# A change to a kernel

A Trainium2 kernel in Tile. Each change is traced through the code before it is run; then its result is given, and at the end why.

## The inputs

From the reference program:

~~~python
D_MODEL = 2048
BATCH = 1
SEQ = 512
DEPTH = 2
GRID_W = 64
HEAD_DIM = 128
N_Q_HEADS = 8
N_KV_HEADS = 2
ATTN_W = N_Q_HEADS * HEAD_DIM
KV_W = N_KV_HEADS * HEAD_DIM
CONV_W = D_MODEL // 4
CONV_K = 3
SGU_GROUPS = 4
SGU_GC = 128
SGU_W = SGU_GROUPS * SGU_GC
CHUNK = 128
Q_BLOCK = 128
MIX_W = ATTN_W + CONV_W + SGU_W
ROPE_THETA = 10000.0
AXIS_ROT = HEAD_DIM // 2
EPS = 1e-6
IN_SPLITS = (ATTN_W, KV_W, KV_W, ATTN_W,
             CONV_W, CONV_W, CONV_W, CONV_W,
             SGU_W, SGU_W, SGU_W)
IN_W = 2 * ATTN_W + 2 * KV_W + 4 * CONV_W + 3 * SGU_W
kernel_name = "hybrid_parallel_attn_conv_sgu_encoder"
_drawn_inputs = setup_inputs
def setup_inputs(seed: int = 0) -> dict:
    key = jax.random.key(seed)
    ks = jax.random.split(key, 12)
    def nrm(k, shape, scale):
        return jax.random.normal(k, shape, jnp.float32) * scale
    return {
        "x": nrm(ks[0], (BATCH, SEQ, D_MODEL), 1.0),
        "norm_w": 1.0 + nrm(ks[1], (DEPTH, D_MODEL), 0.02),
        "w_in": nrm(ks[2], (DEPTH, D_MODEL, IN_W), D_MODEL ** -0.5),
        "q_norm_w": 1.0 + nrm(ks[3], (DEPTH, HEAD_DIM), 0.02),
        "k_norm_w": 1.0 + nrm(ks[4], (DEPTH, HEAD_DIM), 0.02),
        "conv_w": nrm(ks[5], (DEPTH, CONV_W, CONV_K), CONV_K ** -0.5),
        "sgu_norm_w": 1.0 + nrm(ks[6], (DEPTH, SGU_W), 0.02),
        "sgu_w": nrm(ks[7], (DEPTH, SGU_GROUPS, CHUNK, CHUNK), CHUNK ** -0.5),
        "sgu_b": 1.0 + nrm(ks[8], (DEPTH, SGU_GROUPS, CHUNK), 0.01),
        "branch_norm_w": 1.0 + nrm(ks[9], (DEPTH, MIX_W), 0.02),
        "w_out": nrm(ks[10], (DEPTH, MIX_W, D_MODEL), MIX_W ** -0.5),
        "final_norm_w": 1.0 + nrm(ks[11], (D_MODEL,), 0.02),
    }
def setup_inputs(seed=0):
    import zlib
    import numpy as np
    out = dict(_drawn_inputs(seed))
    spreads = {}
    factors = {'q_norm_w': 6.098,
     'k_norm_w': 6.151,
     'sgu_norm_w': 8.0,
     'sgu_b': 8.0,
     'branch_norm_w': 3.604,
     'final_norm_w': 2.906}
    for name, (base, spread) in spreads.items():
        noise = np.random.default_rng([zlib.crc32(name.encode()), seed]).standard_normal(out[name].shape)
        drawn = base * np.exp(spread * noise) if base else spread * noise
        out[name] = __import__('jax').numpy.asarray(drawn.astype(out[name].dtype))
    for name, factor in factors.items():
        out[name] = (out[name] * factor).astype(out[name].dtype)
    return out
~~~

## The kernel

This version passes the check below.

~~~python
from contextlib import ExitStack
import concourse.bass as bass
import concourse.tile as tile
from concourse import mybir
from concourse.masks import make_identity
from concourse._compat import with_exitstack
F32 = mybir.dt.float32
F32R = mybir.dt.float32r
AF = mybir.ActivationFunctionType
ALU = mybir.AluOpType
AX = mybir.AxisListType
P = 128
D = 2048
S = 512
L = 2
KT = D // P
ST = S // P
HD = 128
NQ = 8
NKV = 2
EPS = 1e-6
SCALE = HD ** -0.5
def f32(ap):
    return ap.bitcast(F32)
@with_exitstack
def trunk_kernel(ctx: ExitStack, tc: tile.TileContext, xT, win, wout, wcols, convw, qkw, sgun,
                 sguwT, sgub, fcol, rope, out):
    nc = tc.nc
    MS = bass.MemoryType.PSUM
    const = ctx.enter_context(tc.tile_pool(name="const", bufs=1))
    res = ctx.enter_context(tc.tile_pool(name="res", bufs=1))
    wp = ctx.enter_context(tc.tile_pool(name="wp", bufs=3))
    big = ctx.enter_context(tc.tile_pool(name="big", bufs=1))
    tp = ctx.enter_context(tc.tile_pool(name="tp", bufs=7))
    lay = ctx.enter_context(tc.tile_pool(name="lay", bufs=1))
    sm = ctx.enter_context(tc.tile_pool(name="sm", bufs=8))
    pacc = ctx.enter_context(tc.tile_pool(name="pacc", bufs=4, space=MS))
    pps = ctx.enter_context(tc.tile_pool(name="pps", bufs=4, space=MS))
    uid = [0]
    def nm(s):
        uid[0] += 1
        return f"{s}_{uid[0]}"
    def T(shape=None, dtype=F32):
        return tp.tile([P, S] if shape is None else shape, dtype, tag="t", name=nm("t"))
    def small(n):
        return sm.tile([P, 4], F32, tag="s", name=nm("s"))[:, :n]
    def psum():
        return pps.tile([P, S], F32, tag="ps", name=nm("ps"))
    def load_pair(src):
        raw = wp.tile([P, 2, S], F32, tag="wr", name=nm("wr"))
        nc.sync.dma_start(out=raw, in_=src)
        return raw
    ident = const.tile([P, P], F32, name="ident")
    make_identity(nc, ident)
    ones = const.tile([P, P], F32, name="ones")
    nc.vector.memset(ones, 1.0)
    negh = const.tile([P, 4], F32, name="negh")
    nc.vector.memset(negh, -0.5)
    cs = const.tile([P, 2, ST, HD], F32, name="cs")
    def split(H, Lo, src):
        nc.scalar.copy(H, src)
        nc.vector.tensor_tensor(out=Lo, in0=src, in1=f32(H), op=ALU.subtract)
    def rstd(src, n, inv):
        v = small(n)
        nc.vector.tensor_scalar(out=v, in0=src, scalar1=inv, scalar2=EPS, op0=ALU.mult, op1=ALU.add)
        r = small(n)
        nc.gpsimd.tensor_tensor(out=r, in0=v, in1=negh[:, :n], op=ALU.pow)
        return r
    def token_rstd(Sq, inv, name):
        pc = psum()
        for st in range(ST):
            nc.tensor.matmul(pc[:, st:st + 1], Sq[:, st * P:(st + 1) * P], ones[:, 0:1],
                             start=True, stop=True)
        r = lay.tile([P, ST], F32, tag="rc", name=nm("rc"), bufs=2)
        v = small(ST)
        nc.vector.tensor_scalar(out=v, in0=pc[:, :ST], scalar1=inv, scalar2=EPS, op0=ALU.mult, op1=ALU.add)
        nc.gpsimd.tensor_tensor(out=r, in0=v, in1=negh[:, :ST], op=ALU.pow)
        return r
    def broadcast_rows(r, tag):
        pb = psum()
        for st in range(ST):
            dg = lay.tile([P, P], F32, tag="dg", name=nm("dg"), bufs=2)
            nc.vector.tensor_scalar(out=dg, in0=ident, scalar1=r[:, st:st + 1], scalar2=None, op0=ALU.mult)
            nc.tensor.matmul(pb[:, st * P:(st + 1) * P], ones, dg, start=True, stop=True)
        R = lay.tile([P, S], F32, tag=tag, name=nm(tag))
        nc.scalar.copy(R, pb)
        return R
    class Squares:
        def __init__(self):
            self.t = lay.tile([P, S], F32, tag="sq", name=nm("sq"), bufs=2)
            self.first = True
        def add(self, src):
            if self.first:
                nc.scalar.activation(self.t, src, AF.Square)
                self.first = False
            else:
                q = T()
                nc.scalar.activation(q, src, AF.Square)
                nc.vector.tensor_tensor(out=self.t, in0=self.t, in1=q, op=ALU.add)
    xH = [res.tile([P, S], F32R, tag=f"x{k}", name=f"xH{k}", bufs=2) for k in range(KT)]
    xL = [res.tile([P, S], F32R, tag=f"x{k}", name=f"xL{k}", bufs=2) for k in range(KT)]
    def product(src, cols, Hs, Ls, feature_major, before=None):
        acc = [pacc.tile([P, S], F32, tag="acc", name=nm("acc")) for _ in range(4)]
        for kp in range(KT // 2):
            if before is not None:
                before(kp)
            raw = load_pair(src[kp])
            for j in range(2):
                k = 2 * kp + j
                wH = wp.tile([P, S], F32R, tag="wH", name=nm("wH"))
                wL = wp.tile([P, S], F32R, tag="wL", name=nm("wL"))
                c = cols[:, k:k + 1]
                nc.scalar.activation(wH, raw[:, j], AF.Copy, scale=c)
                nc.vector.scalar_tensor_tensor(out=wL, in0=raw[:, j], scalar=c, in1=f32(wH),
                                               op0=ALU.mult, op1=ALU.subtract)
                for e in range(4):
                    es = slice(e * P, (e + 1) * P)
                    if feature_major:
                        trip = ((wH[:, es], Hs[k]), (wH[:, es], Ls[k]), (wL[:, es], Hs[k]))
                    else:
                        trip = ((Hs[k][:, es], wH), (Hs[k][:, es], wL), (Ls[k][:, es], wH))
                    for i, (a, b) in enumerate(trip):
                        nc.tensor.matmul(acc[e], a, b, start=(k == 0 and i == 0),
                                         stop=(k == KT - 1 and i == 2))
        return acc
    sqx = Squares()
    def load_x(kp):
        raw = load_pair(xT[kp])
        for j in range(2):
            k = 2 * kp + j
            split(xH[k], xL[k], raw[:, j])
            sqx.add(raw[:, j])
    for l in range(L):
        wc = lay.tile([P, 2, KT], F32, tag="wc", name=nm("wc"), bufs=2)
        nc.scalar.dma_start(out=wc, in_=wcols[l])
        if l == 0:
            acc = product(win[l, 0], wc[:, 0], xH, xL, False, before=load_x)
        else:
            acc = product(win[l, 0], wc[:, 0], xH, xL, False)
        if l == 0:
            nc.scalar.dma_start(out=cs, in_=rope)
        qw = lay.tile([P, 2, HD], F32, tag="qw", name=nm("qw"))
        nc.scalar.dma_start(out=qw, in_=qkw[l].partition_broadcast(P))
        cw = lay.tile([P, 4, 3], F32, tag="cw", name=nm("cw"))
        nc.scalar.dma_start(out=cw, in_=convw[l])
        sn = lay.tile([P, 4], F32, tag="sn", name=nm("sn"))
        nc.scalar.dma_start(out=sn, in_=sgun[l])
        sb = lay.tile([P, 4, P], F32, tag="sb", name=nm("sb"))
        nc.scalar.dma_start(out=sb, in_=sgub[l].partition_broadcast(P))
        swr = T()
        nc.scalar.dma_start(out=swr, in_=sguwT[l])
        swH = lay.tile([P, S], F32R, tag="swH", name=nm("swH"))
        swL = lay.tile([P, S], F32R, tag="swL", name=nm("swL"))
        split(swH, swL, swr)
        rx = token_rstd(sqx.t, 1.0 / D, "x")
        Rx = broadcast_rows(rx, "Rx")
        def rope_rows(ps, st, nh, w):
            n = nh * HD
            q = big.tile([P, S], F32, tag="qr", name=nm("qr"), bufs=4)
            qv = q[:, :n]
            nc.scalar.activation(qv, ps[:, :n], AF.Copy, scale=rx[:, st:st + 1])
            t2 = T()
            nc.scalar.activation(t2[:, :n], qv, AF.Square)
            ss = small(nh)
            nc.vector.tensor_reduce(out=ss, in_=t2[:, :n].rearrange("p (h d) -> p h d", d=HD),
                                    axis=AX.X, op=ALU.add)
            rq = rstd(ss, nh, 1.0 / HD)
            t1 = T()
            for h in range(nh):
                hs = slice(h * HD, (h + 1) * HD)
                nc.vector.scalar_tensor_tensor(out=t1[:, hs], in0=q[:, hs], scalar=rq[:, h:h + 1], in1=w,
                                               op0=ALU.mult, op1=ALU.mult)
            n5 = t1[:, :n].rearrange("p (h a b c) -> p h a b c", a=2, b=2, c=32)
            t5 = t2[:, :n].rearrange("p (h a b c) -> p h a b c", a=2, b=2, c=32)
            s5 = cs[:, 1, st].rearrange("p (a b c) -> p a b c", a=2, b=2)
            for b in range(2):
                nc.vector.tensor_tensor(
                    out=t5[:, :, :, b], in0=n5[:, :, :, 1 - b],
                    in1=s5[:, :, b].unsqueeze(1).broadcast_to([P, nh, 2, 32]), op=ALU.mult)
            n3 = t1[:, :n].rearrange("p (h d) -> p h d", d=HD)
            nc.vector.tensor_tensor(out=n3, in0=n3, in1=cs[:, 0, st].unsqueeze(1).broadcast_to([P, nh, HD]),
                                    op=ALU.mult)
            nc.vector.tensor_tensor(out=qv, in0=t1[:, :n], in1=t2[:, :n], op=ALU.add)
            return q
        def transposed(rows, h, tag, bufs):
            tr = psum()
            for st in range(ST):
                nc.tensor.transpose(tr[:, st * P:(st + 1) * P], rows[st][:, h * HD:(h + 1) * HD], ident)
            H = big.tile([P, S], F32R, tag=tag, name=nm(tag), bufs=bufs)
            Lo = big.tile([P, S], F32R, tag=tag, name=nm(tag), bufs=bufs)
            split(H, Lo, tr)
            return H, Lo
        krows, vt = [], []
        for st in range(ST):
            krows.append(rope_rows(acc[st], st, NKV, qw[:, 1]))
            v = T()
            nc.scalar.activation(v[:, :256], acc[st][:, 256:], AF.Copy, scale=rx[:, st:st + 1])
            vt.append(v)
        kT = [transposed(krows, h, "kv", 8) for h in range(NKV)]
        vH = [big.tile([P, 2, 256], F32R, tag="kv", name=nm("vH"), bufs=8) for _ in range(2)]
        vL = [big.tile([P, 2, 256], F32R, tag="kv", name=nm("vL"), bufs=8) for _ in range(2)]
        for st in range(ST):
            split(vH[st // 2][:, st % 2], vL[st // 2][:, st % 2], vt[st][:, :256])
        sqa = Squares()
        oat = []
        def attend(h, qT):
            kh = h // (NQ // NKV)
            pH = big.tile([P, ST, S], F32R, tag="mA", name=nm("pH"), bufs=4)
            pL = big.tile([P, ST, S], F32R, tag="mA", name=nm("pL"), bufs=4)
            qH, qL = qT
            kH, kL = kT[kh]
            for st in range(ST):
                ss = slice(st * P, (st + 1) * P)
                sc = psum()
                nc.tensor.matmul(sc, qH[:, ss], kH, start=True, stop=False)
                nc.tensor.matmul(sc, qH[:, ss], kL, start=False, stop=False)
                nc.tensor.matmul(sc, qL[:, ss], kH, start=False, stop=True)
                mx = small(1)
                nc.vector.tensor_reduce(out=mx, in_=sc, axis=AX.X, op=ALU.max)
                nm_ = small(1)
                nc.vector.tensor_scalar(out=nm_, in0=mx, scalar1=-SCALE, scalar2=None, op0=ALU.mult)
                p = T()
                su = small(1)
                nc.scalar.activation(p, sc, AF.Exp, scale=SCALE, bias=nm_, accum_out=su)
                rs = small(1)
                nc.vector.reciprocal(rs, su)
                nc.vector.tensor_scalar(out=p, in0=p, scalar1=rs, scalar2=None, op0=ALU.mult)
                tr = psum()
                for t in range(ST):
                    nc.tensor.transpose(tr[:, t * P:(t + 1) * P], p[:, t * P:(t + 1) * P], ident)
                trv = tr.rearrange("p (t s) -> p t s", t=ST)
                split(pH[:, :, ss], pL[:, :, ss], trv)
            po = psum()
            ds_ = slice(kh * HD, (kh + 1) * HD)
            for t in range(ST):
                a, b = vH[t // 2][:, t % 2, ds_], vL[t // 2][:, t % 2, ds_]
                nc.tensor.matmul(po, a, pH[:, t], start=(t == 0), stop=False)
                nc.tensor.matmul(po, a, pL[:, t], start=False, stop=False)
                nc.tensor.matmul(po, b, pH[:, t], start=False, stop=(t == ST - 1))
            o = big.tile([P, S], F32, tag="q", name=nm("o"), bufs=16)
            nc.scalar.copy(o, po)
            sqa.add(o)
            oat.append(o)
        def qblock(b):
            acc = product(win[l, 1 + b], wc[:, 0], xH, xL, False)
            rows = [rope_rows(acc[st], st, 4, qw[:, 0]) for st in range(ST)]
            return [transposed(rows, h, "q", 16) for h in range(4)]
        q0 = qblock(0)
        for h in range(4):
            attend(h, q0[h])
        q1 = qblock(1)
        for h in range(4):
            attend(4 + h, q1[h])
        def gate(ps, o):
            g = T()
            nc.vector.tensor_tensor(out=g, in0=ps, in1=Rx, op=ALU.mult)
            nc.scalar.activation(g, g, AF.Silu)
            nc.vector.tensor_tensor(out=o, in0=o, in1=g, op=ALU.mult)
        mH, mL = [None] * KT, [None] * KT
        def finish(sq, inv, os, first, dst):
            r = token_rstd(sq.t, inv, "b")
            R = broadcast_rows(r, "Rb")
            for i, o in enumerate(os):
                nc.vector.tensor_tensor(out=o, in0=o, in1=R, op=ALU.mult)
                h_, l_ = dst(i)
                split(h_, l_, o)
                mH[first + i], mL[first + i] = h_, l_
        sqc = Squares()
        oc = []
        for j in range(4):
            acc = product(win[l, 5 + j], wc[:, 0], xH, xL, True)
            ev = [T() for _ in range(2)]
            hp = tp.tile([P, S + 2], F32, tag="hp", name=nm("hp"), bufs=1)
            nc.vector.memset(hp[:, 0:1], 0.0)
            nc.vector.memset(hp[:, S + 1:S + 2], 0.0)
            nc.vector.tensor_tensor(out=ev[0], in0=acc[0], in1=Rx, op=ALU.mult)
            nc.vector.tensor_tensor(out=hp[:, 1:S + 1], in0=acc[1], in1=Rx, op=ALU.mult)
            nc.vector.tensor_tensor(out=ev[1], in0=acc[2], in1=Rx, op=ALU.mult)
            g = T()
            nc.vector.tensor_tensor(out=g, in0=acc[3], in1=Rx, op=ALU.mult)
            nc.vector.tensor_tensor(out=hp[:, 1:S + 1], in0=hp[:, 1:S + 1], in1=ev[0], op=ALU.mult)
            y = ev[0]
            nc.scalar.activation(y, hp[:, 0:S], AF.Copy, scale=cw[:, j, 0:1])
            nc.vector.scalar_tensor_tensor(out=y, in0=hp[:, 1:S + 1], scalar=cw[:, j, 1:2], in1=y,
                                           op0=ALU.mult, op1=ALU.add)
            nc.vector.scalar_tensor_tensor(out=y, in0=hp[:, 2:S + 2], scalar=cw[:, j, 2:3], in1=y,
                                           op0=ALU.mult, op1=ALU.add)
            o = big.tile([P, S], F32, tag="o", name=nm("o"), bufs=4)
            nc.vector.tensor_tensor(out=o, in0=y, in1=ev[1], op=ALU.mult)
            sqc.add(o)
            nc.scalar.activation(g, g, AF.Silu)
            nc.vector.tensor_tensor(out=o, in0=o, in1=g, op=ALU.mult)
            oc.append(o)
        for b in range(2):
            acc = product(win[l, 3 + b], wc[:, 0], xH, xL, True)
            for e in range(4):
                gate(acc[e], oat[4 * b + e])
        mA = [big.tile([P, ST, S], F32R, tag="mA", name=nm("mA"), bufs=4) for _ in range(4)]
        finish(sqa, 1.0 / 1024, oat, 0, lambda i: (mA[i // 4][:, i % 4], mA[2 + i // 4][:, i % 4]))
        finish(sqc, 1.0 / 512, oc, 8,
               lambda i: tuple(big.tile([P, S], F32R, tag="q", name=nm("mc"), bufs=16) for _ in range(2)))
        acc = product(win[l, 9], wc[:, 0], xH, xL, False)
        vn = []
        for st in range(ST):
            gv = T()
            nc.scalar.activation(gv, acc[st], AF.Gelu, scale=rx[:, st:st + 1])
            sq = T()
            nc.scalar.activation(sq, gv, AF.Square)
            ss = small(4)
            nc.vector.tensor_reduce(out=ss, in_=sq.rearrange("p (g c) -> p g c", c=P), axis=AX.X, op=ALU.add)
            rg = rstd(ss, 4, 1.0 / P)
            gv3 = gv.rearrange("p (g c) -> p g c", c=P)
            nc.vector.tensor_tensor(out=gv3, in0=gv3, in1=rg.unsqueeze(2).broadcast_to([P, 4, P]), op=ALU.mult)
            vh = big.tile([P, S], F32R, tag="kv", name=nm("vh"), bufs=8)
            vl = big.tile([P, S], F32R, tag="kv", name=nm("vl"), bufs=8)
            split(vh, vl, gv)
            vn.append((vh, vl))
        sg = []
        for g in range(4):
            gs = slice(g * P, (g + 1) * P)
            ps = psum()
            for st in range(ST):
                ns = slice(st * P, (st + 1) * P)
                vh, vl = vn[st]
                nc.tensor.matmul(ps[:, ns], vh[:, gs], swH[:, gs], start=True, stop=False)
                nc.tensor.matmul(ps[:, ns], vh[:, gs], swL[:, gs], start=False, stop=False)
                nc.tensor.matmul(ps[:, ns], vl[:, gs], swH[:, gs], start=False, stop=True)
            o = big.tile([P, S], F32, tag="o", name=nm("o"), bufs=4)
            nc.vector.scalar_tensor_tensor(out=o.rearrange("p (n q) -> p n q", q=P),
                                           in0=ps.rearrange("p (n q) -> p n q", q=P), scalar=sn[:, g:g + 1],
                                           in1=sb[:, g].unsqueeze(1).broadcast_to([P, ST, P]),
                                           op0=ALU.mult, op1=ALU.add)
            sg.append(o)
        sqs = Squares()
        for b in range(2):
            acc = product(win[l, 10 + b], wc[:, 0], xH, xL, True)
            us = []
            for e in range(4):
                u = T()
                nc.vector.tensor_tensor(out=u, in0=acc[e], in1=Rx, op=ALU.mult)
                us.append(u)
            for i in range(2):
                nc.scalar.activation(us[i], us[i], AF.Gelu)
                o = sg[2 * b + i]
                nc.vector.tensor_tensor(out=o, in0=o, in1=us[i], op=ALU.mult)
                sqs.add(o)
            for i in range(2):
                nc.scalar.activation(us[2 + i], us[2 + i], AF.Silu)
                o = sg[2 * b + i]
                nc.vector.tensor_tensor(out=o, in0=o, in1=us[2 + i], op=ALU.mult)
        finish(sqs, 1.0 / 512, sg, 12,
               lambda i: tuple(big.tile([P, S], F32R, tag="q", name=nm("ms"), bufs=16) for _ in range(2)))
        sqx = Squares()
        xf = []
        last = l == L - 1
        if last:
            fc = lay.tile([P, KT], F32, tag="fc", name=nm("fc"))
            nc.scalar.dma_start(out=fc, in_=fcol)
        for b in range(4):
            acc = product(wout[l, b], wc[:, 1], mH, mL, True)
            for e in range(4):
                d = 4 * b + e
                if not last:
                    t = T()
                elif b == 0:
                    t = big.tile([P, S], F32, tag="o", name=nm("xf"), bufs=4)
                elif b == 3:
                    t = big.tile([P, S], F32, tag="kv", name=nm("xf"), bufs=8)
                else:
                    t = res.tile([P, S], F32, tag=f"x{e}", name=nm("xf"), bufs=2)
                u = T()
                nc.vector.tensor_tensor(out=u, in0=acc[e], in1=f32(xL[d]), op=ALU.add)
                nc.vector.tensor_tensor(out=t, in0=u, in1=f32(xH[d]), op=ALU.add)
                sqx.add(t)
                if not last:
                    split(xH[d], xL[d], t)
                else:
                    nc.scalar.activation(t, t, AF.Copy, scale=fc[:, d:d + 1])
                    xf.append(t)
    rx = token_rstd(sqx.t, 1.0 / D, "f")
    R = broadcast_rows(rx, "Rx")
    for d in range(KT):
        o = T()
        nc.vector.tensor_tensor(out=o, in0=xf[d], in1=R, op=ALU.mult)
        nc.sync.dma_start(out=out[d], in_=o)
def _columns():
    q, k, v, ga, ci, cb, cc, gc, su, sv, gs = 0, 1024, 1280, 1536, 2560, 3072, 3584, 4096, 4608, 5120, 5632
    blocks = [[k, k + 128, v, v + 128]]
    blocks += [[q + 512 * b + 128 * i for i in range(4)] for b in range(2)]
    blocks += [[ga + 512 * b + 128 * i for i in range(4)] for b in range(2)]
    blocks += [[c + 128 * j for c in (ci, cc, cb, gc)] for j in range(4)]
    blocks += [[sv + 128 * i for i in range(4)]]
    blocks += [[su + 256 * b, su + 256 * b + 128, gs + 256 * b, gs + 256 * b + 128] for b in range(2)]
    return blocks
def kernel(**inputs):
    import numpy as np
    import concourse.bacc as _bacc
    import concourse.tile as _tile
    from concourse.bass_utils import run_bass_kernel_spmd as _run
    a = {n: np.asarray(v) for n, v in inputs.items()}
    def retile(w, blocks):
        cols = np.concatenate([np.arange(c, c + P) for b in blocks for c in b])
        w = w[:, :, cols].reshape(L, KT // 2, 2, P, len(blocks), S)
        return np.ascontiguousarray(w.transpose(0, 4, 1, 3, 2, 5))
    pos = np.arange(S)
    inv_freq = np.float32(10000.0) ** (-np.arange(0, 64, 2, dtype=np.float32) / np.float32(64))
    ang = np.stack([pos // 64, pos % 64], -1).astype(np.float32)[:, :, None] * inv_freq
    ang = np.broadcast_to(ang[:, :, None, :], (S, 2, 2, 32)).astype(np.float32)
    sign = np.array([-1.0, 1.0], np.float32)[None, None, :, None]
    rope = np.stack([np.cos(ang).reshape(S, HD), (np.sin(ang) * sign).reshape(S, HD)])
    rope = rope.reshape(2, ST, P, HD).transpose(2, 0, 1, 3).astype(np.float32)
    arr = {
        "xT": a["x"].reshape(S, D).T.reshape(KT // 2, 2, P, S).transpose(0, 2, 1, 3),
        "win": retile(a["w_in"], _columns()),
        "wout": retile(a["w_out"], [[512 * b + 128 * i for i in range(4)] for b in range(4)]),
        "wcols": np.stack([a["norm_w"], a["branch_norm_w"]], 1).reshape(L, 2, KT, P).transpose(0, 3, 1, 2),
        "convw": a["conv_w"].reshape(L, 4, P, 3).transpose(0, 2, 1, 3),
        "qkw": np.stack([a["q_norm_w"], a["k_norm_w"]], 1),
        "sgun": a["sgu_norm_w"].reshape(L, 4, P).transpose(0, 2, 1),
        "sguwT": a["sgu_w"].transpose(0, 3, 1, 2).reshape(L, P, S),
        "sgub": a["sgu_b"],
        "fcol": a["final_norm_w"].reshape(KT, P).T,
        "rope": rope,
    }
    arr = {n: np.ascontiguousarray(v) for n, v in arr.items()}
    nc = _bacc.Bacc("TRN2", target_bir_lowering=False, num_devices=1, dynamic_dma_scratch_size=1024)
    args = [nc.dram_tensor(f"in_{n}", v.shape, F32, kind="ExternalInput").ap() for n, v in arr.items()]
    args.append(nc.dram_tensor("out_y", (KT, P, S), F32, kind="ExternalOutput").ap())
    with _tile.TileContext(nc) as tc:
        trunk_kernel(tc, *args)
    r = _run(nc, [{f"in_{n}": v for n, v in arr.items()}], core_ids=[0])
    y = r.results[0]["out_y"].reshape(D, S).T
    return np.ascontiguousarray(y).reshape(1, S, D)
~~~

## The check

Each version is built for the chip and then run in the instruction-level simulator with its race detector on. The run must end, and the outputs must be finite and agree with the reference within bounds. A version can fail by a data race, a semaphore race, a deadlock, NaN or inf, wrong values, a read of memory that it has not written, or a refusal by the build. The simulator fills memory that was never written with NaN and refuses most reads of bytes that still belong to an earlier tile. Tile gives a tile its slot at its first write; tiles of one tag take their slots in the order in which the code first writes them, while other ready work may be reordered; a deadlock over slots is found when the kernel is built.

## Change 1, to the kernel above

~~~diff
--- before.py
+++ after.py
@@ -31,21 +31,29 @@
     res = ctx.enter_context(tc.tile_pool(name="res", bufs=1))
     wp = ctx.enter_context(tc.tile_pool(name="wp", bufs=3))
     big = ctx.enter_context(tc.tile_pool(name="big", bufs=1))
-    tp = ctx.enter_context(tc.tile_pool(name="tp", bufs=7))
+    tp = ctx.enter_context(tc.tile_pool(name="tp", bufs=1))
     lay = ctx.enter_context(tc.tile_pool(name="lay", bufs=1))
-    sm = ctx.enter_context(tc.tile_pool(name="sm", bufs=8))
-    pacc = ctx.enter_context(tc.tile_pool(name="pacc", bufs=4, space=MS))
-    pps = ctx.enter_context(tc.tile_pool(name="pps", bufs=4, space=MS))
+    sm = ctx.enter_context(tc.tile_pool(name="sm", bufs=12))
+    pps = ctx.enter_context(tc.tile_pool(name="pps", bufs=1, space=MS))
     uid = [0]
     def nm(s):
         uid[0] += 1
         return f"{s}_{uid[0]}"
-    def T(shape=None, dtype=F32):
-        return tp.tile([P, S] if shape is None else shape, dtype, tag="t", name=nm("t"))
-    def small(n):
-        return sm.tile([P, 4], F32, tag="s", name=nm("s"))[:, :n]
-    def psum():
-        return pps.tile([P, S], F32, tag="ps", name=nm("ps"))
+    T_BUFS = {"t": 4, "qr": 4, "p": 3}
+    P_BUFS = {"acc": 4, "sc": 2, "tr": 1, "ps": 1}
+    def T(tag="t"):
+        return tp.tile([P, S], F32, tag=tag, name=nm(tag), bufs=T_BUFS[tag])
+    def small(n, tag="s"):
+        return sm.tile([P, 4], F32, tag=tag, name=nm(tag))[:, :n]
+    def psum(tag="ps"):
+        return pps.tile([P, S], F32, tag=tag, name=nm(tag), bufs=P_BUFS[tag])
+    banks = {"seq": ["acc"] * 4, "at": 0}
+    def accumulators():
+        got = []
+        for _ in range(4):
+            got.append(psum(banks["seq"][banks["at"] % len(banks["seq"])]))
+            banks["at"] += 1
+        return got
     def load_pair(src):
         raw = wp.tile([P, 2, S], F32, tag="wr", name=nm("wr"))
         nc.sync.dma_start(out=raw, in_=src)
@@ -86,7 +94,8 @@
         nc.scalar.copy(R, pb)
         return R
     class Squares:
-        def __init__(self):
+        def __init__(self, tag="t"):
+            self.tag = tag
             self.t = lay.tile([P, S], F32, tag="sq", name=nm("sq"), bufs=2)
             self.first = True
         def add(self, src):
@@ -94,13 +103,13 @@
                 nc.scalar.activation(self.t, src, AF.Square)
                 self.first = False
             else:
-                q = T()
+                q = T(self.tag)
                 nc.scalar.activation(q, src, AF.Square)
                 nc.vector.tensor_tensor(out=self.t, in0=self.t, in1=q, op=ALU.add)
     xH = [res.tile([P, S], F32R, tag=f"x{k}", name=f"xH{k}", bufs=2) for k in range(KT)]
     xL = [res.tile([P, S], F32R, tag=f"x{k}", name=f"xL{k}", bufs=2) for k in range(KT)]
     def product(src, cols, Hs, Ls, feature_major, before=None):
-        acc = [pacc.tile([P, S], F32, tag="acc", name=nm("acc")) for _ in range(4)]
+        acc = accumulators()
         for kp in range(KT // 2):
             if before is not None:
                 before(kp)
@@ -131,6 +140,7 @@
             split(xH[k], xL[k], raw[:, j])
             sqx.add(raw[:, j])
     for l in range(L):
+        banks.update(seq=["acc"] * 4, at=0)
         wc = lay.tile([P, 2, KT], F32, tag="wc", name=nm("wc"), bufs=2)
         nc.scalar.dma_start(out=wc, in_=wcols[l])
         if l == 0:
@@ -156,7 +166,7 @@
         Rx = broadcast_rows(rx, "Rx")
         def rope_rows(ps, st, nh, w):
             n = nh * HD
-            q = big.tile([P, S], F32, tag="qr", name=nm("qr"), bufs=4)
+            q = T("qr")
             qv = q[:, :n]
             nc.scalar.activation(qv, ps[:, :n], AF.Copy, scale=rx[:, st:st + 1])
             t2 = T()
@@ -183,7 +193,7 @@
             nc.vector.tensor_tensor(out=qv, in0=t1[:, :n], in1=t2[:, :n], op=ALU.add)
             return q
         def transposed(rows, h, tag, bufs):
-            tr = psum()
+            tr = psum("tr")
             for st in range(ST):
                 nc.tensor.transpose(tr[:, st * P:(st + 1) * P], rows[st][:, h * HD:(h + 1) * HD], ident)
             H = big.tile([P, S], F32R, tag=tag, name=nm(tag), bufs=bufs)
@@ -201,7 +211,7 @@
         vL = [big.tile([P, 2, 256], F32R, tag="kv", name=nm("vL"), bufs=8) for _ in range(2)]
         for st in range(ST):
             split(vH[st // 2][:, st % 2], vL[st // 2][:, st % 2], vt[st][:, :256])
-        sqa = Squares()
+        sqa = Squares("p")
         oat = []
         def attend(h, qT):
             kh = h // (NQ // NKV)
@@ -211,21 +221,21 @@
             kH, kL = kT[kh]
             for st in range(ST):
                 ss = slice(st * P, (st + 1) * P)
-                sc = psum()
+                sc = psum("sc")
                 nc.tensor.matmul(sc, qH[:, ss], kH, start=True, stop=False)
                 nc.tensor.matmul(sc, qH[:, ss], kL, start=False, stop=False)
                 nc.tensor.matmul(sc, qL[:, ss], kH, start=False, stop=True)
-                mx = small(1)
+                mx = small(1, "sa")
                 nc.vector.tensor_reduce(out=mx, in_=sc, axis=AX.X, op=ALU.max)
-                nm_ = small(1)
+                nm_ = small(1, "sa")
                 nc.vector.tensor_scalar(out=nm_, in0=mx, scalar1=-SCALE, scalar2=None, op0=ALU.mult)
-                p = T()
-                su = small(1)
+                p = T("p")
+                su = small(1, "sa")
                 nc.scalar.activation(p, sc, AF.Exp, scale=SCALE, bias=nm_, accum_out=su)
-                rs = small(1)
+                rs = small(1, "sa")
                 nc.vector.reciprocal(rs, su)
                 nc.vector.tensor_scalar(out=p, in0=p, scalar1=rs, scalar2=None, op0=ALU.mult)
-                tr = psum()
+                tr = psum("tr")
                 for t in range(ST):
                     nc.tensor.transpose(tr[:, t * P:(t + 1) * P], p[:, t * P:(t + 1) * P], ident)
                 trv = tr.rearrange("p (t s) -> p t s", t=ST)
@@ -237,14 +247,14 @@
                 nc.tensor.matmul(po, a, pH[:, t], start=(t == 0), stop=False)
                 nc.tensor.matmul(po, a, pL[:, t], start=False, stop=False)
                 nc.tensor.matmul(po, b, pH[:, t], start=False, stop=(t == ST - 1))
-            o = big.tile([P, S], F32, tag="q", name=nm("o"), bufs=16)
+            o = big.tile([P, S], F32, tag="qa", name=nm("o"), bufs=8)
             nc.scalar.copy(o, po)
             sqa.add(o)
             oat.append(o)
         def qblock(b):
             acc = product(win[l, 1 + b], wc[:, 0], xH, xL, False)
             rows = [rope_rows(acc[st], st, 4, qw[:, 0]) for st in range(ST)]
-            return [transposed(rows, h, "q", 16) for h in range(4)]
+            return [transposed(rows, h, "qa" if b == 0 else "qb", 8) for h in range(4)]
         q0 = qblock(0)
         for h in range(4):
             attend(h, q0[h])
@@ -252,7 +262,7 @@
         for h in range(4):
             attend(4 + h, q1[h])
         def gate(ps, o):
-            g = T()
+            g = T("qr")
             nc.vector.tensor_tensor(out=g, in0=ps, in1=Rx, op=ALU.mult)
             nc.scalar.activation(g, g, AF.Silu)
             nc.vector.tensor_tensor(out=o, in0=o, in1=g, op=ALU.mult)
@@ -269,14 +279,14 @@
         oc = []
         for j in range(4):
             acc = product(win[l, 5 + j], wc[:, 0], xH, xL, True)
-            ev = [T() for _ in range(2)]
+            ev = [T("qr") for _ in range(2)]
             hp = tp.tile([P, S + 2], F32, tag="hp", name=nm("hp"), bufs=1)
             nc.vector.memset(hp[:, 0:1], 0.0)
             nc.vector.memset(hp[:, S + 1:S + 2], 0.0)
             nc.vector.tensor_tensor(out=ev[0], in0=acc[0], in1=Rx, op=ALU.mult)
             nc.vector.tensor_tensor(out=hp[:, 1:S + 1], in0=acc[1], in1=Rx, op=ALU.mult)
             nc.vector.tensor_tensor(out=ev[1], in0=acc[2], in1=Rx, op=ALU.mult)
-            g = T()
+            g = T("qr")
             nc.vector.tensor_tensor(out=g, in0=acc[3], in1=Rx, op=ALU.mult)
             nc.vector.tensor_tensor(out=hp[:, 1:S + 1], in0=hp[:, 1:S + 1], in1=ev[0], op=ALU.mult)
             y = ev[0]
@@ -291,6 +301,7 @@
             nc.scalar.activation(g, g, AF.Silu)
             nc.vector.tensor_tensor(out=o, in0=o, in1=g, op=ALU.mult)
             oc.append(o)
+        banks.update(seq=["acc"] * 4 + ["sc"] * 2, at=0)
         for b in range(2):
             acc = product(win[l, 3 + b], wc[:, 0], xH, xL, True)
             for e in range(4):
@@ -298,11 +309,11 @@
         mA = [big.tile([P, ST, S], F32R, tag="mA", name=nm("mA"), bufs=4) for _ in range(4)]
         finish(sqa, 1.0 / 1024, oat, 0, lambda i: (mA[i // 4][:, i % 4], mA[2 + i // 4][:, i % 4]))
         finish(sqc, 1.0 / 512, oc, 8,
-               lambda i: tuple(big.tile([P, S], F32R, tag="q", name=nm("mc"), bufs=16) for _ in range(2)))
+               lambda i: tuple(big.tile([P, S], F32R, tag="qb", name=nm("mc"), bufs=8) for _ in range(2)))
         acc = product(win[l, 9], wc[:, 0], xH, xL, False)
         vn = []
         for st in range(ST):
-            gv = T()
+            gv = T("qr")
             nc.scalar.activation(gv, acc[st], AF.Gelu, scale=rx[:, st:st + 1])
             sq = T()
             nc.scalar.activation(sq, gv, AF.Square)
@@ -318,7 +329,7 @@
         sg = []
         for g in range(4):
             gs = slice(g * P, (g + 1) * P)
-            ps = psum()
+            ps = psum("tr")
             for st in range(ST):
                 ns = slice(st * P, (st + 1) * P)
                 vh, vl = vn[st]
@@ -336,7 +347,7 @@
             acc = product(win[l, 10 + b], wc[:, 0], xH, xL, True)
             us = []
             for e in range(4):
-                u = T()
+                u = T("qr")
                 nc.vector.tensor_tensor(out=u, in0=acc[e], in1=Rx, op=ALU.mult)
                 us.append(u)
             for i in range(2):
@@ -349,7 +360,7 @@
                 o = sg[2 * b + i]
                 nc.vector.tensor_tensor(out=o, in0=o, in1=us[2 + i], op=ALU.mult)
         finish(sqs, 1.0 / 512, sg, 12,
-               lambda i: tuple(big.tile([P, S], F32R, tag="q", name=nm("ms"), bufs=16) for _ in range(2)))
+               lambda i: tuple(big.tile([P, S], F32R, tag="qa", name=nm("ms"), bufs=8) for _ in range(2)))
         sqx = Squares()
         xf = []
         last = l == L - 1
~~~

### Trace

1. The hunks, in order.
- Pools: `tp` and `pps` default to bufs=1, `sm` goes to 12, `pacc` is removed. `T` takes tags t (4 slots), qr (4), p (3). `psum` takes acc (4), sc (2), tr (1), ps (1). `accumulators()` draws four tiles from `banks["seq"]`.
- `Squares` takes a tag for its temporary.
- `product` calls `accumulators()`.
- The layer start resets the sequence to four acc.
- `rope_rows`: `q` moves from `big` to `T("qr")`.
- `transposed`: `tr` uses PSUM tag tr.
- `sqa = Squares("p")`.
- `attend`: `sc` on tag sc, scalars on sa, `p` on p, `tr` on tr, `o` on qa (8 slots).
- `qblock`: block 0 on qa, block 1 on qb, 8 slots each.
- `gate` and the conv loop: `g` and `ev` on qr.
- Before the gate products the sequence becomes four acc plus two sc.
- `mc` on qb, `gv` on qr, SGU `ps` on tr, `u` on qr, `ms` on qa.

2. PSUM space. Each tile is [128, 512] fp32, 2048 bytes per partition, one bank. 4+2+1+1 = 8 banks, which the Trainium skill's page "PSUM — Partial Sum Buffer" gives as the number per partition. It fits exactly.

3. SBUF space, per partition. Before: t 7×2048 + big qr 4×2048 = 22528 bytes. After: t 4, qr 4, p 3 = 11×2048 = 22528 bytes. Tag q 16×2048 becomes qa 8 + qb 8, again 32768 bytes. The scalars go from 8 tiles of 16 bytes to 24 (s and sa, 12 each), a growth of 256 bytes before padding. The growth is small, so no total is formed.

4. Tag t falls from 7 slots to 4. How many t tiles must be live together? Before the key loop, `sqx.add` temporaries are released after their add, and `swr` after `split(swH, swL, swr)`. The key loop follows:

`krows.append(rope_rows(acc[st], st, NKV, qw[:, 1]))`
`v = T()`
`nc.scalar.activation(v[:, :256], acc[st][:, 256:], AF.Copy, scale=rx[:, st:st + 1])`
`vt.append(v)`

In `rope_rows`, `t2 = T()` and `t1 = T()` keep the default tag t. Both are read by one instruction:

`nc.vector.tensor_tensor(out=qv, in0=t1[:, :n], in1=t2[:, :n], op=ALU.add)`

First writes on tag t, in code order: t2, t1, v for each `st`.
- st=0: t2, t1 live (2), released after the add; v0 stays.
- st=1: v0, t2, t1 (3); then v0, v1 stay.
- st=2: v0, v1, t2, t1 (4), exactly the slot count; then v0, v1, v2 stay.
- st=3: v0, v1, v2 and t2 fill all 4 slots. t1 is a fifth tile.

The t2 of st=3 is released only after the add, which also reads t1. So t1 can only take a slot from v0, v1 or v2.

5. Can an early `v` be released before the rope of st=3 ends? The only readers of `vt[st]` are in

`split(vH[st // 2][:, st % 2], vL[st // 2][:, st % 2], vt[st][:, :256])`

Ready work may be reordered, so the position of this line after the loop does not decide it. The split writes `vH` and `vL`, which are on tag kv, and tiles of one tag are first written in code order. The earlier writes on kv come from

`kT = [transposed(krows, h, "kv", 8) for h in range(NKV)]`

where `split(H, Lo, tr)` writes H and Lo. So `vH[0]` cannot be first written before kH and kL of both heads. Those read `tr`, filled by

`nc.tensor.transpose(tr[:, st * P:(st + 1) * P], rows[st][:, h * HD:(h + 1) * HD], ident)`

for st = 0..3, so they need `krows[3]`. The final value of `krows[3]` is the add of step 4, which needs t1 of st=3. The cycle: t1(3) needs a t slot; the slot needs the split of v0; that split needs the first write of `vH[0]`, ordered after kH; kH needs the transpose of `krows[3]`; that needs t1(3). With 7 slots the peak of 5 fitted. With 4 it does not, in layer 0, on every schedule.

6. Tag qa, 8 slots. `qblock(0)` writes 4 heads × (H, Lo) = 8 tiles, filling it. In `attend(0)`, `o` is written after `po`, which follows all four `sc` groups, the last readers of qH and qL of head 0. Two slots come free per head and one is taken: after head 3, four o tiles are live and four slots are free. Heads 4..7 read qb and add four more o tiles, 8 in all. `finish(sqa, ...)` splits the o tiles into mA and releases them before the 8 `ms` tiles are written. The `ms` tiles are last read in the `wout` products, ahead of the next layer's `qblock(0)`. The count never exceeds 8.

7. Tag qb: 8 tiles from `qblock(1)`, released by heads 4..7, then 8 `mc` tiles. No overlap is forced.

8. Tag qr, 4 slots. `krows` holds 4 until both key transposes are done; `rows` holds 4 likewise. The conv loop holds ev[0], ev[1], g, which is 3. `gate` and `gv` hold one at a time, `us` holds 4. All are within the count.

9. Tag p, 3 slots: `p` is released after its four transposes, the `sqa` temporary after its add. Tag sa: four scalars per `st` against 12 slots. Neither binds.

10. PSUM tr and ps, one slot each. Each `tr` is read only by its own split, whose destinations (pH, pL on mA, or the kv/qa/qb tiles) do not depend on a later `tr`. On ps, `po`, `pc` and `pb` are each evacuated before the next is written. This serialises work and forms no cycle.

11. The six-entry sequence. Gate b=0 takes at=0..3: acc ×4. Gate b=1 takes at=4..7: sc, sc, acc, acc. `win[l, 9]` takes at=8..11: acc, acc, sc, sc. The next takes at=12..15: acc ×4. No product asks for more than 2 sc or 4 acc, and each waits only on evacuations of earlier products. Each accumulator is a whole-bank tile opened by `start=(k == 0 and i == 0)`, so no stale written-bits are used.

12. No operand changes engine, memory space or dtype; only pools, tags and slot counts move, and each renamed tile keeps its writer ahead of its first reader.

13. Weighing. Steps 2, 3 and 6 to 12 close. Steps 4 and 5 give a slot cycle on tag t in the key loop of layer 0: five tiles needed, four slots, and the release of the `v` tiles ordered behind kT through tag kv. It does not depend on timing, and a deadlock over slots is found at build time, before any simulation could show a race or wrong values. The forecast is a deadlock reported by the build.

Verdict before the run: it deadlocks (chance of passing: 4 in 100).

### Result

The version deadlocked.

~~~text
DeadlockException: Deadlock detected!
Tile hp_644_2820 (needed by I-2821, InstMemset from kernel.py::284) is waiting for a slot of tag 'hp' of pool 'tp' (bufs=1); all of that tag's slots are held by hp_595_2525.
Tile qw_1340_6673 (needed by I-6674, InstDMACopy from kernel.py::153) is waiting for a slot of tag 'qw' of pool 'lay' (bufs=1); all of that tag's slots are held by qw_70_495.
Tile cw_1341_6675 (needed by I-6676, InstDMACopy from kernel.py::155) is waiting for a slot of tag 'cw' of pool 'lay' (bufs=1); all of that tag's slots are held by cw_71_497.
Tile sn_1342_6677 (needed by I-6678, InstDMACopy from kernel.py::157) is waiting for a slot of tag 'sn' of pool 'lay' (bufs=1); all of that tag's slots are held by sn_72_499.
Tile sb_1343_6679 (needed by I-6680, InstDMACopy from kernel.py::159) is waiting for a slot of tag 'sb' of pool 'lay' (bufs=1); all of that tag's slots are held by sb_73_501.
Tile wr_149_780 (needed by I-781, InstDMACopy from kernel.py::59) is waiting for a slot of tag 'wr' of pool 'wp' (bufs=3); all of that tag's slots are held by wr_134_678, wr_139_712, wr_144_746.
Tile wH_137_696 (needed by I-698, InstActivation from kernel.py::122) is waiting for a slot of tag 'wH' of pool 'wp' (bufs=3); all of that tag's slots are held by wH_130_646, wH_132_662, wH_135_680.
Tile tr_117_618 (needed by I-619, InstMatmult from kernel.py::198) is waiting for a slot of tag 'tr' of pool 'pps' (bufs=1); all of that tag's slots are held by tr_114_609.
Tile acc_128_643 (needed by I-659, InstMatmult from kernel.py::132) is waiting for a slot of tag 'acc' of pool 'pps' (bufs=4); all of that tag's slots are held by acc_125_640, acc_126_641, acc_127_642, acc_6_127.
Tile t_112_600 (needed by I-601, InstTensorScalarPtr from kernel.py::181) is waiting for a slot of tag 't' of pool 'tp' (bufs=4); all of that tag's slots are held by t_106_588, t_108_592, t_92_550, t_99_569.
[cut]
~~~

## Trying a fix

Steps 4 and 5 found it: the fifth tile is t_112 (t1, line 181), its holders are v tiles t_92, t_99, t_106 and t2 t_108, with bufs=4. A repair must release each v before the next rope; a fifth slot costs 2048 bytes, so reordering is chosen.

~~~diff
--- before.py
+++ after.py
@@ -201,15 +201,13 @@
             split(H, Lo, tr)
             return H, Lo
-        krows, vt = [], []
+        krows = []
+        vH = [big.tile([P, 2, 256], F32R, tag="kv", name=nm("vH"), bufs=8) for _ in range(2)]
+        vL = [big.tile([P, 2, 256], F32R, tag="kv", name=nm("vL"), bufs=8) for _ in range(2)]
         for st in range(ST):
             krows.append(rope_rows(acc[st], st, NKV, qw[:, 1]))
             v = T()
             nc.scalar.activation(v[:, :256], acc[st][:, 256:], AF.Copy, scale=rx[:, st:st + 1])
-            vt.append(v)
+            split(vH[st // 2][:, st % 2], vL[st // 2][:, st % 2], v[:, :256])
         kT = [transposed(krows, h, "kv", 8) for h in range(NKV)]
-        vH = [big.tile([P, 2, 256], F32R, tag="kv", name=nm("vH"), bufs=8) for _ in range(2)]
-        vL = [big.tile([P, 2, 256], F32R, tag="kv", name=nm("vL"), bufs=8) for _ in range(2)]
-        for st in range(ST):
-            split(vH[st // 2][:, st % 2], vL[st // 2][:, st % 2], vt[st][:, :256])
         sqa = Squares("p")
         oat = []
~~~

Each v is now split before the next rope, and vH and vL take their kv slots ahead of kT, so in code order tag t peaks at two in the key loop and three in the output loop. Tag kv still holds eight. No space is added; the tile sizes sum to about 227 KB of 229,376 bytes, so a padding surprise or a hidden second cycle is the remaining risk. Both seem unlikely. Chance of passing: 90 in 100.

The patched version passed the check.

The pass confirms that splitting each `v` in its trip cures the cycle; the patched version was not run on a chip. In the forecast, "three in the output loop" is false: `u` is free once `t` is written, before the `sqx` temporary, so tag t peaks at two there. Given up is some freedom of order: on tag kv the key tiles now follow `vH` and `vL`. The try also asks too much in "must release each v before the next rope": one `v` released before `t1` of the last trip would leave four slots enough. Setting "t" to 5 in `T_BUFS` would also break the cycle, but it would probably not fit. It raises the tile sizes from 227,128 to 229,176 bytes of 229,376, and padding the 24 scalar tiles from 16 to 32 bytes alone adds 384. It was not run.

## Why change 1 failed

The check's stated rule decides the case: tiles of one tag are first written in the order in which the code writes them. It puts the first write of `vH[0]` after the `kT` tiles on tag kv, even though its own input is ready much earlier. The message does not show this kv link in its printed part; it follows from the code. Before the change, `bufs=7` of pool `tp` protected the same lines.

On a chip. The build stops while the instructions are being ordered, so no program exists and nothing reaches a chip.

The trace in hindsight. Steps 4 and 5 decided it, and both hold.

Step 10 is false for the tag in "Each `tr` is read only by its own split": the SGU tile `ps = psum("tr")` is read by a `scalar_tensor_tensor` into `o`, on tag o. No cycle follows from it. Step 11 is incomplete in "each waits only on evacuations of earlier products": the first accumulators on tag sc, in the second gate product, also wait for the readers of the `sc = psum("sc")` tiles of `attend`. That work comes earlier, so no cycle follows there either.

The sums in steps 2, 3 and 11 recount correctly: 8 banks, 22528, 32768 and 256 bytes. Step 3 formed no total; the patched version keeps these pools and passes, which settles that the space and the slot counts of steps 6 to 11 suffice. The trace named no second fault, and the run showed none.

To carry over. When a change cuts the slots of a tag, count the tiles that a loop keeps in a list plus the temporaries of its last trip. Then check whether the readers of the kept tiles write a tag whose earlier tiles depend on that last trip.
